# A change to a kernel

A Trainium2 kernel in Tile. Each change is traced through the code before it is run; then its result is given, and at the end why.

## The inputs

From the reference program:

~~~python
D_MODEL = 1024
BATCH = 1
SEQ = 512
DEPTH = 1
DEC_BATCH = 8
DEC_SEQ = 4
PAST_LEN = 4096
PAGE_SIZE = 128
SSD_INNER = D_MODEL
SSD_HEAD_DIM = 64
SSD_HEADS = SSD_INNER // SSD_HEAD_DIM
SSD_GROUPS = 2
SSD_STATE = 64
SSD_CONV = 4
SSD_CONV_CH = SSD_INNER + 2 * SSD_GROUPS * SSD_STATE
MLSTM_INNER = D_MODEL
MLSTM_HEADS = 4
MLSTM_HEAD_DIM = MLSTM_INNER // MLSTM_HEADS
CHUNK = 128
D_FF = ((8 * D_MODEL // 3 + 255) // 256) * 256
FFN_CONV = 3
IN_SPLITS = (SSD_INNER, SSD_CONV_CH, SSD_HEADS, MLSTM_INNER, MLSTM_INNER, MLSTM_INNER,
             2 * MLSTM_HEADS, MLSTM_INNER, 2 * D_MODEL)
N_IN = SSD_INNER + SSD_CONV_CH + SSD_HEADS + 4 * MLSTM_INNER + 2 * MLSTM_HEADS + 2 * D_MODEL
ALPHA = (2 * DEPTH) ** 0.25
BETA = (8 * DEPTH) ** -0.25
EPS = 1e-5
kernel_name = "hybrid_ssd_mlstm_convffn_step"
_first_inputs = setup_inputs
_narrow_inputs = setup_inputs
~~~

The reference program's inputs, by name, type and shape:

~~~text
x_prompt: float32 [1, 512, 1024]
x_sample: float32 [8, 4, 1024]
state_ssd: float32 [1, 8, 16, 64, 64]
state_ssd_conv: float32 [1, 8, 3, 1280]
state_mlstm_c: float32 [1, 8, 4, 256, 256]
state_mlstm_n: float32 [1, 8, 4, 256]
state_mlstm_m: float32 [1, 8, 4]
state_ffn_conv: float32 [1, 8, 2, 5632]
w_in: float32 [1, 1024, 8472]
ssd_conv_w: float32 [1, 4, 1280]
ssd_conv_b: float32 [1, 1280]
ssd_dt_bias: float32 [1, 16]
ssd_a_log: float32 [1, 16]
ssd_d: float32 [1, 16]
ssd_norm_w: float32 [1, 1024]
mlstm_gate_b: float32 [1, 8]
mlstm_norm_w: float32 [1, 1024]
w_branch_a: float32 [1, 1024, 1024]
w_branch_b: float32 [1, 1024, 1024]
w_out: float32 [1, 1024, 1024]
ln1_g: float32 [1, 1024]
ln1_b: float32 [1, 1024]
ffn_w_up: float32 [1, 1024, 5632]
ffn_conv_w: float32 [1, 3, 5632]
ffn_conv_b: float32 [1, 5632]
ffn_w_down: float32 [1, 2816, 1024]
ln2_g: float32 [1, 1024]
ln2_b: float32 [1, 1024]
~~~

## The kernel

This version passes the check below. Parts that the changes do not touch are left out, as marked.

~~~python
from contextlib import ExitStack, contextmanager
import concourse.bass as bass
import concourse.tile as tile
from concourse import mybir
from concourse._compat import with_exitstack
F32 = mybir.dt.float32
F32R = mybir.dt.float32r
BF16 = mybir.dt.bfloat16
AF = mybir.ActivationFunctionType
ALU = mybir.AluOpType
PSUM = bass.MemoryType.PSUM
T = 544
TP = 512
HF = ((0, 272), (272, 544))
NB = 8
DFF = 2816
NF = DFF // 128
ALPHA = 2.0 ** 0.25
EPS = 1e-5
BIG = 2.0 ** 100
_P = {}
_n = 0
# ... lines 23 to 29 left out
NPRM = _n
_C = {}
# ... lines 32 to 39 left out
NCON = _n
@with_exitstack
def hybrid_step(ctx: ExitStack, tc: tile.TileContext, h):
    nc = tc.nc
    V, S, G, PE = nc.vector, nc.scalar, nc.gpsimd, nc.tensor
    con = ctx.enter_context(tc.tile_pool(name="con", bufs=1))
    wp = ctx.enter_context(tc.tile_pool(name="wp", bufs=2))
    kt = ctx.enter_context(tc.tile_pool(name="kt", bufs=1))
    pmm = ctx.enter_context(tc.tile_pool(name="pmm", bufs=4, space=PSUM))
    pms = ctx.enter_context(tc.tile_pool(name="pms", bufs=4, space=PSUM))
    def xt(name, dt=F32R):
        return kt.tile([128, T], dt, tag="x", name=name, bufs=16)
    def yt(shape, name, dt=F32):
        return kt.tile(shape, dt, tag="y", name=name, bufs=32)
    def qt(shape, name, dt=F32):
        return kt.tile(shape, dt, tag="q", name=name, bufs=12)
    def mm_ps(name="mm"):
        return pmm.tile([128, 512], F32, tag="mm", name=name)
    def ps(name="ps"):
        return pms.tile([128, 512], F32, tag="ps", name=name)
    def split(hi, lo, src, scale=None):
        if scale is None:
            S.copy(hi, src)
            V.tensor_sub(lo, src, hi.bitcast(F32))
        else:
            S.activation(hi, src, AF.Copy, scale=scale)
            V.scalar_tensor_tensor(lo, src, scale, hi.bitcast(F32), ALU.mult, ALU.subtract)
    def w_tiles():
        raw = wp.tile([128, 1024], F32, tag="raw", name="wraw", bufs=3)
        wh = wp.tile([128, 1024], F32R, tag="wh", name="wh", bufs=2)
        wl = wp.tile([128, 1024], F32R, tag="wl", name="wl", bufs=2)
        return raw, wh, wl
    side = []
    def aside(pieces, rate=1):
        side.append((pieces, rate))
    def load_w(src, n=1024, share=False):
        with tc.high_priority(offset=1000000):
            out = load_w_(src, n, share)
        for _ in range(side[0][1] if side else 0):
            if next(side[0][0], None) is None:
                side.pop(0)
                break
        return out
    def flush():
        while side:
            for _ in side.pop(0)[0]:
                pass
    @contextmanager
    def behind_weights():
        with tc.issue_after(last_split[0].ins), tc.issue_after(last_split[1].ins):
            yield
    last_split = [None, None]
    def load_w_(src, n, share):
        raw, wh, wl = w_tiles()
        nc.sync.dma_start(out=raw[:, :n], in_=src)
        last_split[0] = S.copy(wh[:, :n], raw[:, :n])
        m = 768 if share else n
        last_split[1] = V.tensor_sub(wl[:, :m], raw[:, :m], wh[:, :m].bitcast(F32))
        if m < n:
            G.tensor_sub(wl[:, m:n], raw[:, m:n], wh[:, m:n].bitcast(F32))
        return wh, wl
    def gemm_k(psl, w0, w1, x, first, last, halves=(0, 1)):
        xh, xl = x
        for p, hf in zip(psl, halves):
            a, b = HF[hf]
            PE.matmul(p[:, :272], w0, xh[:, a:b], start=first, stop=False)
            PE.matmul(p[:, :272], w0, xl[:, a:b], start=False, stop=False)
        for p, hf in zip(psl, halves):
            a, b = HF[hf]
            PE.matmul(p[:, :272], w1, xh[:, a:b], start=False, stop=last)
    def gemm(srcs, X, halves=(0, 1), share=False, bank=None):
        if not isinstance(srcs, list):
            srcs = [(srcs, 8)]
        psl = [(bank or mm_ps)() for _ in halves]
        kk = 0
        for src, nk in srcs:
            wh, wl = load_w(src, nk * 128, share)
            for k in range(nk):
                c = slice(k * 128, k * 128 + 128)
                gemm_k(psl, wh[:, c], wl[:, c], X[kk], kk == 0, kk == len(X) - 1, halves)
                kk += 1
        return psl
    epsc = con.tile([128, 4], F32, name="epsc")
    V.memset(epsc[:, 0:1], EPS)
    V.memset(epsc[:, 1:2], -0.5)
    V.memset(epsc[:, 2:3], 4 * EPS)
    warm = yt([128, 128], "warm", BF16)
    V.memset(warm, 1.0)
    S.copy(epsc[:, 3:4], epsc[:, 0:1])
    pwarm = ps("pwarm")
    for i in range(32):
        PE.matmul(pwarm[:, 0:128], warm, warm, start=True, stop=True)
    X = []
    psf = [[mm_ps(), mm_ps()] for _ in range(2)] + [[ps(), ps()] for _ in range(2)]
    prm = con.tile([128, NPRM], F32, name="prm")
    cst = con.tile([128, NCON], F32, name="cst")
    for k2 in range(4):
        raw, wh, wl = w_tiles()
        for k in (2 * k2, 2 * k2 + 1):
            c = slice((k % 2) * 512, (k % 2) * 512 + 512)
            xr = yt([128, T], "xraw")
            nc.sync.dma_start(out=xr, in_=h["xT"][k])
            nc.scalar.dma_start(out=raw[:, c], in_=h["w0"][k])
            X.append((xt("xh"), xt("xl")))
            S.copy(X[k][0], xr)
            if k == 0:
                V.tensor_copy(wh[:, c], raw[:, c])
            V.tensor_sub(X[k][1], xr, X[k][0].bitcast(F32))
            if k == 0:
                V.tensor_sub(wl[:, c], raw[:, c], wh[:, c].bitcast(F32))
            else:
                split(wh[:, c], wl[:, c], raw[:, c])
            for w, part in ((wh, 0), (wh, 1), (wl, 0)):
# ... lines 153 to 161 left out
    def P(name, i=None, n=1):
        a, b = _P[name]
        return prm[:, a:b] if i is None else prm[:, a + i : a + i + n]
    def C(name):
        a, b = _C[name]
        return cst[:, a:b]
    ident = C("ident")
    sela = con.tile([128, 16], F32R, name="sela")
    V.tensor_copy(sela, C("sela"))
    selw = con.tile([128, 4], F32R, name="selw")
    V.tensor_copy(selw, C("selm"))
    selm = con.tile([128, 4], F32R, name="selm")
    V.tensor_scalar(selm, C("selm"), -1.0, None, ALU.mult)
    identb = con.tile([128, 128], BF16, name="identb")
    V.tensor_copy(identb, ident)
    mneg32 = con.tile([128, 16, 32], BF16, name="mneg32")
    V.memset(mneg32, 0.0)
    V.tensor_scalar(
        mneg32[0:32], C("tri32")[0:32].unsqueeze(1).to_broadcast([32, 16, 32]), BIG, -BIG,
        ALU.mult, ALU.add,
    )
    w1 = h["w1"]
    OFF = dict(z=0, xs=8, q=15, k=23, v=31, o=39, ga=47, gb=55)
    mixp = ExitStack()
    big = mixp.enter_context(tc.tile_pool(name="big", bufs=1))
    work = mixp.enter_context(tc.tile_pool(name="work", bufs=1))
    def w2(shape, name, dt=F32):
        return work.tile(shape, dt, tag="w2", name=name, bufs=5)
    def w4(shape, name, dt=F32):
        return work.tile(shape, dt, tag="w4", name=name, bufs=3)
    def vmt(shape, name, dt=F32):
        return work.tile(shape, dt, tag="vm", name=name, bufs=1)
    def tiny(shape, name, dt=F32):
        return work.tile(shape, dt, tag="tiny", name=name, bufs=6)
    tm = big.tile([128, 5, 128], F32, name="tm")
    mHL = big.tile([128, T], F32R, name="mHL")
    wHL = big.tile([128, T], F32R, name="wHL")
    wcb = big.tile([128, 4, 12], F32, name="wcb")
    wse = big.tile([32, 4], F32, name="wse")
    dend = big.tile([32, 16], F32, name="dend")
    mo = big.tile([36, 9], F32, name="mo")
    smp = big.tile([128, 24, 32], F32, name="smp")
    def hl(dst, src, a):
        n = a.stop - a.start
        G.memset(dst.bitcast(F32), 0.0)
        S.copy(dst[0:n], src[a])
        (V if a.start else G).tensor_sub(dst[32 : 32 + n], src[a], dst[0:n].bitcast(F32))
    R = slice(32, 36)
    def row(n, name):
        return qt([n, T], name)
    rmask = row(36, "rmask")
    nc.scalar.dma_start(out=rmask, in_=h["rmask"])
    u = row(68, "u")
    for p, (a, b) in zip(psf[0], HF):
        V.tensor_scalar(
            u[:, a:b], p[0:68, :272], P("rb")[0:68], C("sgn")[0:68], ALU.add, ALU.mult
        )
    ea, w_, lw, z0 = (row(36, n) for n in ("ea", "w_", "lw", "z0"))
    G.memset(z0, 0.0)
    V.scalar_tensor_tensor(ea, u[0:36], -1.0, u[0:36], ALU.mult, ALU.max)
    S.preload_act_table_set("natural_log_exp_and_others")
    S.activation(ea, ea, AF.Exp, scale=-1.0)
    V.tensor_scalar(w_, ea, 1.0, None, ALU.add)
    S.activation(lw, w_, AF.Ln)
    V.scalar_tensor_tensor(w_, w_, -1.0, ea, ALU.add, ALU.subtract)
    V.tensor_scalar(ea, ea, -0.5, 1.0, ALU.mult, ALU.add)
    V.tensor_mul(w_, w_, ea)
    V.scalar_tensor_tensor(w_, u[0:36], 0.0, w_, ALU.max, ALU.subtract)
    sp = lw
    V.tensor_add(sp, w_, lw)
    rt = row(128, "rt")
    G.memset(rt, 0.0)
    V.tensor_copy(rt[0:16], sp[0:16])
# ... lines 235 to 237 left out
    V.tensor_scalar(dtar[0:16], sp[0:16], arow, -1.0, ALU.mult, ALU.mult)
    acs = row(16, "acs")
    V.tensor_tensor_scan(acs, rmask[0:16], dtar[0:16], 0.0, ALU.mult, ALU.add)
    ecs = row(16, "ecs")
    S.activation(ecs, acs, AF.Exp)
    V.tensor_copy(rt[64:80], acs)
    aHL = qt([128, 288], "aHL", F32R)
    G.memset(aHL.bitcast(F32), 0.0)
    ah = qt([16, T], "ah", F32R)
    S.copy(ah, acs)
    for r in range(2):
        o = aHL[:, 0:256].rearrange("p (c t) -> p c t", c=4)
        hi, fu = (
            x[:, 0:512].rearrange("p (c r t) -> p c r t", c=4, r=2)[:, :, r] for x in (ah.bitcast(F32), acs)
        )
        G.tensor_copy(o[64 * r : 64 * r + 16], hi)
        G.tensor_sub(o[64 * r + 32 : 64 * r + 48], fu, hi)
    G.tensor_copy(aHL[0:16, 256:288], ah[:, 512:544].bitcast(F32))
    G.tensor_sub(aHL[32:48, 256:288], acs[:, 512:544], ah[:, 512:544].bitcast(F32))
    aS = aHL[:, 256:288]
    eHL = qt([128, T], "eHL", F32R)
    hl(eHL, ecs, slice(0, 16))
    lf, bcu, gr = ea, w_, u
    V.tensor_scalar(lf[R], sp[R], -1.0, None, ALU.mult)
    V.tensor_tensor_scan(bcu[R], rmask[R], lf[R], 0.0, ALU.mult, ALU.add)
    V.tensor_copy(gr[R], u[64:68])
    V.tensor_sub(gr[R], gr[R], bcu[R])
    V.tensor_copy(rt[R], gr[R])
# ... lines 266 to 269 left out
    mrow, mt, mp, wi = lw, ea, w_, z0
    V.tensor_tensor_scan(mrow[R], z0[R], gr[R], 0.0, ALU.add, ALU.max)
    hl(mHL, mrow, R)
    V.tensor_add(mt[R], bcu[R], mrow[R])
    V.tensor_scalar(mp[R, 0:128], mrow[R, 0:128], -1.0, None, ALU.mult)
    V.tensor_sub(
        mp[R, 128:512].rearrange("p (c t) -> p c t", c=3),
        mt[R, 127:511:128].unsqueeze(2).to_broadcast([4, 3, 128]),
        mrow[R, 128:512].rearrange("p (c t) -> p c t", c=3),
    )
    V.tensor_sub(
        mp[R, 512:544].rearrange("p (c t) -> p c t", c=8),
        m0.unsqueeze(2).to_broadcast([4, 8, 4]),
        mrow[R, 512:544].rearrange("p (c t) -> p c t", c=8),
    )
    S.activation(wi[R], mp[R], AF.Exp)
    hl(wHL, wi, R)
    S.activation(rt[96:100], mt[R], AF.Exp, scale=-1.0)
    V.tensor_copy(mo[R, 0:1], mt[R, 511:512])
# ... lines 289 to 316 left out
    xs = [yt([128, T], "xs") for _ in range(8)]
    def conv(j, psl):
        raw = yt([128, 571], "craw")
        G.memset(raw[:, 0:3], 0.0)
        rs_ = raw[:, 515:571].rearrange("p (b i) -> p b i", b=8)
        G.tensor_copy(rs_[:, :, 0:3], hist[:, j])
        with tc.high_priority(offset=1000000):
# ... lines 324 to 337 left out
        dst = bt if j == 8 else ct if j == 9 else xs[j]
# ... lines 339 to 364 left out
    V.tensor_copy(dend, pt[0:32, 128 : 128 + 16])
    nc.gpsimd.dma_start(out=h["o_sconv"], in_=cvo)
    gps = (slice(0, 64), slice(64, 128))
    SM = slice(512, 544)
    btok = yt([128, 4, 128], "btok")
    pb = ps("pb")
    for c in range(4):
        PE.transpose(pb[:, c * 128 : c * 128 + 128], bt[:, c * 128 : c * 128 + 128], ident)
    S.copy(btok, pb.rearrange("p (c n) -> p c n", c=4))
    cbm = yt([128, 2, 4, 64], "cbm")
    for g in range(2):
        pb = ps("pb")
        for c in range(4):
            for r in range(2):
                tk = slice(c * 128 + r * 64, c * 128 + r * 64 + 64)
                PE.matmul(
                    pb[gps[r], c * 64 : c * 64 + 64], bt[gps[g], tk], ct[gps[g], tk], start=True, stop=True
                )
        V.tensor_mul(
            cbm[:, g], pb[:, 0:256].rearrange("p (c n) -> p c n", c=4),
            C("triq").unsqueeze(1).to_broadcast([128, 4, 64]),
        )
    def ssd_pair(j):
        px = ps("px")
        for c in range(4):
            PE.transpose(px[:, c * 128 : c * 128 + 128], xs[j][:, c * 128 : c * 128 + 128], ident)
        xdt = w2([128, 4, 2, 64], "xdt")
        V.tensor_mul(
            xdt, px.rearrange("p (c i e) -> p c i e", c=4, i=2),
            tm[:, 0:4, j:16:8].unsqueeze(3).to_broadcast([128, 4, 2, 64]),
        )
        sel = yt([128, 3, 2, 64], "sel", F32R)
        S.copy(
            sel, C("selb")[:, 6 * j : 6 * j + 6].rearrange("p (z m) -> p z m", z=3).unsqueeze(3).to_broadcast(
                [128, 3, 2, 64])
        )
        sel = sel.rearrange("p z m e -> p z (m e)")
        pl = ps("pl")
        p4 = pl.rearrange("p (i c t) -> p i c t", i=2, c=4)
        for i in range(2):
            PE.matmul(
                pl[:, 256 * i : 256 * i + 256], sel[:, i], aHL[:, 0:256], start=True, stop=True
            )
        ld = yt([128, 2, 4, 64], "ld")
        for i in range(2):
            asum = tm[:, 0:4, 64 + 8 * i + j : 65 + 8 * i + j].to_broadcast([128, 4, 64])
            V.tensor_tensor(ld[:, i], p4[:, i], asum, ALU.min)
            V.tensor_sub(ld[:, i], ld[:, i], asum)
        S.activation(ld, ld, AF.Exp)
        xdw = w2([128, 4, 2, 64], "xdw")
        for i in range(2):
            G.tensor_mul(xdw[:, :, i], xdt[:, :, i], ld[:, i, :, 63:64].to_broadcast([128, 4, 64]))
        V.tensor_mul(ld, ld, cbm)
        pe_ = ps("pe")
        PE.matmul(pe_, sel[:, 2], eHL[:, 0:512], start=True, stop=True)
        ch = yt([128, 512], "ch")
        V.tensor_mul(ch[:, 64:512], pe_[:, 64:512], ct[:, 64:512])
        cd = tiny([128, 8], "cd")
        V.tensor_copy(cd, pe_[:, 63:512:64])
        pst = [ps("pst") for _ in range(2)]
        for c in range(4):
            for r in range(2):
                for i in range(2):
                    PE.matmul(
                        pst[r][gps[i], c * 64 : c * 64 + 64], btok[gps[r], c, gps[i]], xdw[gps[r], c, i],
                        start=True, stop=True,
                    )
        hv = w2([128, 8, 64], "hv")
        V.tensor_copy(hv[:, 0], pst[0][:, 0:64])
        for k in range(1, 8):
            o = (k // 2) * 64
            V.scalar_tensor_tensor(
                hv[:, k], hv[:, k - 1], cd[:, k : k + 1], pst[k % 2][:, o : o + 64], ALU.mult, ALU.add
            )
        nc.gpsimd.dma_start(out=h["o_hp"][:, j], in_=hv[:, 7])
        py = [ps("py") for _ in range(2)]
        for c in range(4):
            for r in range(2):
                for i in range(2):
                    PE.matmul(
                        py[r][gps[i], c * 64 : c * 64 + 64], xdt[gps[r], c, i], ld[gps[r], i, c],
                        start=True, stop=True,
                    )
        po = ps("po")
        for k in range(1, 8):
            tk = slice(k * 64, k * 64 + 64)
            for i in range(2):
                PE.matmul(po[gps[i], tk], hv[gps[i], k - 1], ch[gps[i], tk], start=True, stop=True)
        x4 = xs[j][:, 0:512].rearrange("p (c r t) -> p c r t", c=4, r=2)
        for r in range(2):
            V.scalar_tensor_tensor(
                x4[:, :, r], x4[:, :, r], P("dd", j), py[r][:, 0:256].rearrange("p (c t) -> p c t", c=4),
                ALU.mult, ALU.add,
            )
        V.tensor_add(xs[j][:, 64:512], xs[j][:, 64:512], po[:, 64:512])
    for j in range(8):
        ssd_pair(j)
    def ssd_samples():
        h0 = []
        for b in range(8):
            t_ = yt([128, 8, 64], "h0")
            nc.sync.dma_start(out=t_, in_=h["h0"][b])
            h0.append(t_)
        btk = tiny([32, 128], "btk")
        pb0, pb1 = ps("pb0"), ps("pb1")
        PE.transpose(pb0[0:32, 0:128], bt[:, SM], ident)
        for g in range(2):
            PE.matmul((pb0, pb1)[g][0:32, 128:160], bt[gps[g], SM], ct[gps[g], SM], start=True, stop=True)
        S.copy(btk, pb0[0:32, 0:128])
        cb_ = tiny([32, 2, 32], "cbs")
        for g in range(2):
            V.tensor_mul(cb_[:, g], (pb0, pb1)[g][0:32, 128:160], C("tri32")[0:32])
        xdt = w4([32, 8, 2, 64], "xdts")
        for q in range(2):
            px = ps("px")
            for j in range(4):
                PE.transpose(px[0:32, j * 128 : j * 128 + 128], xs[4 * q + j][:, SM], ident)
            for i in range(2):
                V.tensor_mul(
                    xdt[:, 4 * q : 4 * q + 4, i],
                    px[0:32].rearrange("p (j i e) -> p j i e", j=4, i=2)[:, :, i],
                    tm[0:32, 4, 8 * i + 4 * q : 8 * i + 4 * q + 4].unsqueeze(2).to_broadcast([32, 4, 64]),
                )
        acm = yt([128, 16, 32], "acm", F32R)
        V.tensor_mul(
            acm, aS.bitcast(F32).unsqueeze(1).to_broadcast([128, 16, 32]),
            sela.bitcast(F32).unsqueeze(2).to_broadcast([128, 16, 32]),
        )
        sd = yt([128, 16, 32], "sd", F32R)
        V.tensor_scalar(
            sd, sela.bitcast(F32).unsqueeze(2).to_broadcast([128, 16, 32]), -1.0, None, ALU.mult
        )
        on = yt([128, 128], "on", F32R)
# ... lines 498 to 502 left out
        p3 = pl.rearrange("p (h t) -> p h t", h=16)
        PE.matmul(p3, on, acm, start=True, stop=False)
        PE.matmul(p3, am, sd, start=False, stop=False)
        PE.matmul(p3, identb, mneg32, start=False, stop=True)
        ld = yt([32, 16, 32], "lds")
        S.activation(ld, p3[0:32], AF.Exp)
        for g in range(2):
            V.tensor_mul(
                ld[:, 8 * g : 8 * g + 8], ld[:, 8 * g : 8 * g + 8],
                cb_[:, g].unsqueeze(1).to_broadcast([32, 8, 32]),
            )
        xw = w4([128, 2, 8, 64], "xw", F32R)
        for i in range(2):
            t_ = yt([32, 8, 64], "xdws")
            V.tensor_mul(
                t_, xdt[:, :, i], dend[:, 8 * i : 8 * i + 8].unsqueeze(2).to_broadcast([32, 8, 64])
            )
            S.copy(xw[0:32, i], t_)
            S.copy(xw[32:64, i], t_)
            V.tensor_sub(xw[64:96, i], t_, xw[0:32, i].bitcast(F32))
            V.tensor_sub(xw[96:128, i], t_, xw[0:32, i].bitcast(F32))
        bst = tiny([128, 128], "bst", F32R)
        S.copy(bst[0:32], btk)
        S.copy(bst[64:96], btk)
        V.tensor_sub(bst[32:64], btk, bst[0:32].bitcast(F32))
        V.tensor_sub(bst[96:128], btk, bst[0:32].bitcast(F32))
        btm = {}
        for g in range(2):
            for q in range(2):
                t_ = yt([128, 4, 128], "btm", F32R)
                G.memset(t_[:, :, gps[1 - g]].bitcast(F32), 0.0)
                V.tensor_mul(
                    t_[:, :, gps[g]], bst[:, gps[g]].bitcast(F32).unsqueeze(1).to_broadcast([128, 4, 64]),
                    C("bm")[:, 4 * q : 4 * q + 4].unsqueeze(2).to_broadcast([128, 4, 64]),
                )
                btm[g, q] = t_
        cs = [tiny([128, 32], "cs", F32R) for _ in range(2)]
        split(cs[0], cs[1], ct[:, SM])
        cm = []
        for q in range(2):
            t_ = yt([128, 4, 128], "cm", F32R)
            G.memset(t_.bitcast(F32), 0.0)
            for part in range(2):
                for g in range(2):
                    o = 64 * part + 32 * g
                    V.tensor_mul(
                        t_[gps[g], :, o : o + 32],
                        cs[part][gps[g]].bitcast(F32).unsqueeze(1).to_broadcast([64, 4, 32]),
                        C("bmq")[gps[g], 128 * q : 128 * q + 128].rearrange("p (b t) -> p b t", b=4),
                    )
            cm.append(t_)
        eg = tiny([16, 2, 2, 32], "eg")
        V.tensor_mul(
            eg, ecs[:, SM].unsqueeze(1).unsqueeze(1).to_broadcast([16, 2, 2, 32]),
            C("g2")[0:16].unsqueeze(1).unsqueeze(3).to_broadcast([16, 2, 2, 32]),
        )
        ee = tiny([16, 8, 8], "ee")
        V.tensor_mul(
            ee, ecs[:, 515:544:4].unsqueeze(1).to_broadcast([16, 8, 8]),
            C("m8")[0:16].unsqueeze(2).to_broadcast([16, 8, 8]),
        )
        pe_ = ps("pe")
        PE.matmul(pe_[:, 0:8], eg.rearrange("p a g t -> p (a g t)"), C("m8")[0:16], start=True, stop=True)
        PE.matmul(
            pe_[:, 8:72].rearrange("p (k b) -> p k b", k=8), C("selg")[0:16], ee, start=True, stop=True
        )
        cd = tiny([128, 72], "cds")
        V.tensor_copy(cd, pe_[:, 0:72])
        cde = cd[:, 8:72].rearrange("p (k b) -> p k b", k=8)
        po = ps("po")
        for b in range(8):
            hh_, hl_ = yt([128, 512], "hh", F32R), yt([128, 512], "hl", F32R)
            f = h0[b].rearrange("p k e -> p (k e)")
            split(hh_, hl_, f)
            for m_, st in ((hh_, b == 0), (hl_, False)):
                PE.matmul(po, cm[b // 4][:, b % 4], m_, start=st, stop=b == 7 and not st and m_ is hl_)
            pst = ps("pst")
            for g in range(2):
                PE.matmul(
                    pst, btm[g, b // 4][:, b % 4], xw[:, g].rearrange("p k e -> p (k e)"),
                    start=g == 0, stop=g == 1,
                )
            G.tensor_mul(h0[b], h0[b], cde[:, :, b : b + 1].to_broadcast([128, 8, 64]))
            V.tensor_add(f, f, pst)
            nc.gpsimd.dma_start(out=h["o_hs"][b], in_=h0[b])
        yo = yt([128, 8, 64], "yo")
        V.tensor_mul(
            yo, po.rearrange("p (k e) -> p k e", k=8), cd[:, 0:8].unsqueeze(2).to_broadcast([128, 8, 64])
        )
        py = ps("py")
        rg = C("rg").rearrange("p (g t) -> p g t", g=2)
        for j in range(8):
            for i in range(2):
                o = py[gps[i], j * 32 : j * 32 + 32]
                PE.matmul(o, xdt[:, j, i], ld[:, 8 * i + j], start=j == 0, stop=False)
        for j in range(8):
            for i in range(2):
                o = py[gps[i], j * 32 : j * 32 + 32]
                PE.matmul(o, yo[:, j], rg[:, i], start=False, stop=j == 7)
        for j in range(8):
            V.scalar_tensor_tensor(
                xs[j][:, SM], xs[j][:, SM], P("dd", j), py[:, j * 32 : j * 32 + 32], ALU.mult, ALU.add
            )
    ssd_samples()
    def qkv_head(hd):
        out = []
        for s in range(3):
            for d in range(2):
                j = 2 * hd + d
                psl = gemm(w1[OFF["qkv"[s]] + j], X)
                t_ = qt([128, T], "qkv"[s])
                for p, (a, b) in zip(psl, HF):
                    S.copy(t_[:, a:b], p[:, :272])
                G.tensor_copy(smp[:, 8 * s + j], t_[:, SM])
                out.append(t_)
        return out[0:2], out[2:4], out[4:6]
    heads = [qkv_head(hd) for hd in range(2)]
    sq = yt([128, T], "sqsum")
    Y = []
    for j in range(8):
        psl = gemm(w1[OFF["z"] + j], X)
        tz = yt([128, T], "tz")
        for p, (a, b) in zip(psl, HF):
            S.activation(tz[:, a:b], p[:, :272], AF.Tanh, scale=0.5)
            V.scalar_tensor_tensor(tz[:, a:b], tz[:, a:b], 1.0, p[:, :272], ALU.add, ALU.mult)
        V.tensor_mul(xs[j], xs[j], tz)
        if j == 0:
            S.activation(sq, xs[j], AF.Square)
        else:
            s2 = yt([128, T], "sq2")
            S.activation(s2, xs[j], AF.Square)
            G.tensor_add(sq, sq, s2)
        yh, yl = yt([128, T], "yh", F32R), yt([128, T], "yl", F32R)
        split(yh, yl, xs[j], scale=P("nw", j))
        Y.append((yh, yl))
    rsa = big.tile([128, T], F32, name="rsa")
    for i, (a, b) in enumerate(HF):
        pq = ps("pq")
        PE.matmul(pq[:, :272], C("mean"), sq[:, a:b], start=True, stop=True)
        S.activation(rsa[:, a:b], pq[:, :272], AF.Ln, bias=epsc[:, 2:3])
    S.activation(rsa, rsa, AF.Exp, scale=-0.5)
    hmt = []
    def o_gate(js):
        for j in js:
            psl = gemm(w1[OFF["o"] + j], X)
            t_ = yt([128, T], "hmt")
            for p, (a, b) in zip(psl, HF):
                S.activation(t_[:, a:b], p[:, :272], AF.Tanh, scale=0.5)
            V.tensor_scalar(t_, t_, 1.0, P("mw", j), ALU.add, ALU.mult)
            hmt.append(t_)
# ... lines 653 to 734 left out
        def product(p, terms):
            for i, ((ah, al), (bh, bl)) in enumerate(terms):
                last = i == len(terms) - 1
                PE.matmul(p, ah, bh, start=i == 0, stop=False)
                PE.matmul(p, ah, bl, start=False, stop=False)
                PE.matmul(p, al, bh, start=False, stop=last)
# ... lines 741 to 904 left out
    def branch_a(j):
        pg = gemm(w1[OFF["ga"] + j], X)
        t_ = yt([128, T], "av")
        for p, (a, b) in zip(pg, HF):
            S.activation(t_[:, a:b], p[:, :272], AF.Tanh, scale=0.5)
        V.scalar_tensor_tensor(t_, t_, 1.0, rsa, ALU.add, ALU.mult)
        pa = gemm(h["wa"][j], Y)
        for p, (a, b) in zip(pa, HF):
            V.tensor_mul(t_[:, a:b], t_[:, a:b], p[:, :272])
        av.append(t_)
    aside(mlstm_head(0, *heads[0]), 2)
    o_gate(range(6))
    flush()
    for hd in (1, 2):
        aside(mlstm_head(hd, *heads[hd]), 2)
        heads.append(qkv_head(hd + 1))
        flush()
    aside(mlstm_head(3, *heads[3]), 3)
    aside(mlstm_samples(), 2)
    o_gate(range(6, 8))
    for j in range(8):
        branch_a(j)
    gb = []
    def gate_b(j):
        pg = gemm(w1[OFF["gb"] + j], X)
        t_ = qt([128, T], "gb")
        for p, (a, b) in zip(pg, HF):
            ins = S.activation(t_[:, a:b], p[:, :272], AF.Tanh, scale=0.5)
        gb.append(t_)
        return ins
    gate_b(0)
    gate_b(1)
    gate_b(2)
    flush()
    H = []
    for j in range(8):
        hh, hl_ = yt([128, T], "hh", F32R), yt([128, T], "hl", F32R)
        split(hh, hl_, hmt[j], scale=0.5)
        H.append((hh, hl_))
    M = []
    for j in range(8):
        if j < 5:
            last_tanh = gate_b(j + 3)
        if j == 1:
            xres = [qt([128, T], "xres") for _ in range(8)]
            for k in range(8):
                nc.gpsimd.dma_start(out=xres[k], in_=h["xT"][k])
        t_ = gb[j]
        pb = gemm(h["wb"][j], H)
        for p, (a, b) in zip(pb, HF):
            V.scalar_tensor_tensor(t_[:, a:b], t_[:, a:b], 1.0, p[:, :272], ALU.add, ALU.mult)
        V.tensor_add(t_, t_, av[j])
        mh, ml = yt([128, T], "mh", F32R), yt([128, T], "ml", F32R)
        split(mh, ml, t_, scale=0.5)
# ... lines 959 to 961 left out
    fp = ffn.enter_context(tc.tile_pool(name="fp", bufs=1))
    def ft(shape, name):
        return fp.tile(shape, F32, tag="fw", name=name, bufs=12)
    def lt(name, bufs):
        return fp.tile([128, 272], F32, tag=name, name=name, bufs=bufs)
    table = "natural_log_exp_and_others"
    class Norm:
        def __init__(self, r, hf, emit, sums, n):
            self.n = n
            self.r, self.hf, self.emit = r, hf, emit
            self.split = emit is emit1
            self.sum, self.sq = (t[:, slice(*HF[hf])] for t in sums)
        def before(self, k):
            if k >= self.n:
                V.scalar_tensor_tensor(self.r[k], self.r[k], ALPHA, self.neg, ALU.mult, ALU.add)
        def tile(self, k, p):
            if k < self.n:
                V.scalar_tensor_tensor(self.r[k], self.r[k], ALPHA, p, ALU.mult, ALU.add)
                if k == 0:
                    G.tensor_copy(self.sum, self.r[0])
                else:
                    G.tensor_add(self.sum, self.sum, self.r[k])
                if k == self.n - 1:
                    self.centre()
            else:
                V.tensor_add(self.r[k], self.r[k], p)
                self.late(k)
        def centre(self):
            c = ps("pcen")[:, :272]
            PE.matmul(c, C("ones"), self.sum, start=True, stop=True)
            self.neg = self.sum
            V.tensor_scalar(self.neg, c, -1.0 / (128 * self.n), None, ALU.mult)
            for k in range(self.n):
                V.tensor_add(self.r[k], self.r[k], self.neg)
                s = self.sq if k == 0 else lt("lsq", 2)
                S.activation(s, self.r[k], AF.Square)
                if k:
                    G.tensor_add(self.sq, self.sq, s)
        def late(self, k):
            s = lt("lsq", 2)
            S.activation(s, self.r[k], AF.Square)
            if k == self.n:
                self.dl, self.va = ps("pdel")[:, :272], ps("pvar")[:, :272]
            PE.matmul(self.dl, C("mean"), self.r[k], start=k == self.n, stop=k == 7)
            if k < 7:
                G.tensor_add(self.sq, self.sq, s)
            else:
                PE.matmul(self.va, C("mean"), self.sq, start=True, stop=False)
                PE.matmul(self.va, C("mean"), s, start=False, stop=True)
# ... lines 1011 to 1029 left out
        def finish_aside(self, n):
            def pieces():
                it = self.finish(n)
                while True:
                    with behind_weights():
                        if next(it, None) is None:
                            return
                    yield 1
            aside(pieces())
        def finish_now(self):
            for _ in self.finish(8):
                pass
    JW, JD = 1, 7
    X1 = [(xt("x1h"), xt("x1l")) for _ in range(8)]
    def emit1(k, hf, x, rs):
        b = P("b1", k)
        V.scalar_tensor_tensor(x, x, P("g1", k), rs, ALU.mult, ALU.mult)
        hi, lo = (t[:, slice(*HF[hf])] for t in X1[k])
        S.activation(hi, x, AF.Identity, bias=b)
        V.scalar_tensor_tensor(lo, x, b, hi.bitcast(F32), ALU.add, ALU.subtract)
    def in_order(product, ln, n):
        for j in range(n):
            product(ln, j)
        for j in range(n, 8):
            product(ln[:1], j)
        ln[0].finish_aside(2 if n < 3 else 4)
        for j in range(n, 8):
            product(ln[1:], j)
        flush()
    def wo(lns, j):
        for ln in lns:
            ln.before(j)
        psl = gemm(h["wo"][j], M, [ln.hf for ln in lns], len(lns) == 1)
        for ln, p in zip(lns, psl):
            ln.tile(j, p[:, :272])
# ... lines 1065 to 1069 left out
    fh = fp.tile([128, 44, 8, 2], F32, name="fh")
    nc.gpsimd.dma_start(out=fh, in_=h["fconv"])
    fo = fp.tile([128, 44, 18], F32, name="fo")
    def up_raw(j):
        raw = ft([128, 562], "fraw")
        G.memset(raw[:, 0:2], 0.0)
        G.tensor_copy(raw[:, 514:562].rearrange("p (b i) -> p b i", b=8)[:, :, 0:2], fh[:, j])
        return raw
    def up_a(raw, p):
        S.copy(raw[:, 2:274], p[:, :272])
    def up_b(raw, p, j):
        rs_ = raw[:, 514:562].rearrange("p (b i) -> p b i", b=8)
        S.copy(raw[:, 274:514], p[:, :240])
        S.copy(rs_[:, :, 2:6], p[:, 240:272].rearrange("p (b i) -> p b i", b=8))
        G.tensor_copy(fo[:, j, 0:2], raw[:, 512:514])
        G.tensor_copy(fo[:, j, 2:18].rearrange("p (b i) -> p b i", b=8), rs_[:, :, 4:6])
# ... lines 1086 to 1089 left out
        for t in range(1, 3):
            V.scalar_tensor_tensor(
                acc[:, 0:560], raw[:, t : t + 560], P("fw", 3 * j + t), acc[:, 0:560], ALU.mult, ALU.add
            )
        return acc
    HS = []
    def up_out(gate, val):
        ins = S.activation(gate[:, 0:560], gate[:, 0:560], AF.Silu)
        hp = ft([128, T], "hp")
        V.tensor_mul(hp[:, 0:512], gate[:, 0:512], val[:, 0:512])
        sv = [x[:, 514:562].rearrange("p (b i) -> p b i", b=8)[:, :, 0:4] for x in (gate, val)]
        V.tensor_mul(hp[:, 512:544].rearrange("p (b i) -> p b i", b=8), sv[0], sv[1])
        new = qt if len(HS) < 6 else yt
        hi, lo = new([128, T], "fh_", F32R), new([128, T], "fl_", F32R)
        split(hi, lo, hp)
        HS.append((hi, lo))
        return ins
    NA = 3
    raws = {}
    ln[1].finish_aside(2)
    for f in range(NA):
        for j in (f, f + NF):
            raws[j] = up_raw(j)
            up_a(raws[j], gemm(h["wu"][j], X1, (0,), True)[0])
    flush()
    for f in range(NF):
        accs = []
        for j in (f, f + NF):
            if f < NA:
                accs.append(up_b(raws[j], gemm(h["wu"][j], X1, (1,), True)[0], j))
            else:
                psl = gemm(h["wu"][j], X1)
                raw = up_raw(j)
                up_a(raw, psl[0])
                accs.append(up_b(raw, psl[1], j))
        last_silu = up_out(*accs)
    nc.gpsimd.dma_start(out=h["o_fconv"], in_=fo)
    r2 = [[ft([128, 2, 272], "r2") for _ in range(4)] for _ in range(2)]
    def emit2(k, hf, x, rs):
        g, b = P("g2", k), P("b2", k)
        if k < 6:
            V.scalar_tensor_tensor(x, x, g, rs, ALU.mult, ALU.mult)
            S.activation(x, x, AF.Identity, bias=b)
        else:
            G.tensor_mul(x, x, rs)
            V.tensor_scalar(x, x, g, b, ALU.mult, ALU.add)
        if k % 2:
            nc.sync.dma_start(out=h["o_y"][hf, k // 2], in_=r2[hf][k // 2])
    def down(lns, j):
        srcs = [(h["wd"][j, :, 0:1024], 8), (h["wd"][j, :, 1024:2048], 8), (h["wd"][j, :, 2048:2816], 6)]
        for ln in lns:
            x = [t[:, slice(*HF[ln.hf])].bitcast(F32) for t in X1[j]]
            G.tensor_add(ln.r[j], x[0], x[1])
            ln.before(j)
        psl = gemm(srcs, HS, [ln.hf for ln in lns], len(lns) == 1)
        for ln, p in zip(lns, psl):
            ln.tile(j, p[:, :272])
# ... lines 1147 to 1156 left out
    def put(name, a):
        lo, hi = _C[name]
        a = np.asarray(a, np.float32)
        assert a.shape[1] == hi - lo, name
        c[: a.shape[0], lo:hi] = a
# ... lines 1162 to 1187 left out
_OUTS = {
# ... lines 1189 to 1191 left out
def kernel(**inputs):
# ... lines 1193 to 1198 left out
    def blocks(w):
        K, N = w.shape
        return np.ascontiguousarray(
            w.reshape(K // 128, 128, N // 128, 128).transpose(2, 1, 0, 3).reshape(N // 128, 128, K)
        )
    def chan(v):
        return v.reshape(-1, 128).T
# ... lines 1206 to 1218 left out
    w0 = np.concatenate([small, xbc[:, 1024:], xbc[:, :128]], 1)
# ... lines 1220 to 1227 left out
    def put(name, val):
        lo, hi = _P[name]
        prm[: val.shape[0], lo:hi] = val
# ... lines 1231 to 1268 left out
    for name, arr in d.items():
        arrays[f"in_{name}"] = arr
        hd[name] = nc.dram_tensor(f"in_{name}", arr.shape, F32, kind="ExternalInput").ap()
    for name, shape in _OUTS.items():
        hd[name] = nc.dram_tensor(f"out_{name}", shape, F32, kind="ExternalOutput").ap()
# ... lines 1274 to 1297 left out
~~~

## The check

Each version is built for the chip and then run in the instruction-level simulator with its race detector on. The run must end, and the outputs must be finite and agree with the reference within bounds. A version can fail by a data race, a semaphore race, a deadlock, NaN or inf, wrong values, a read of memory that it has not written, or a refusal by the build. The simulator fills memory that was never written with NaN and refuses most reads of bytes that still belong to an earlier tile. Tile gives a tile its slot at its first write; tiles of one tag take their slots in the order in which the code first writes them, while other ready work may be reordered; a deadlock over slots is found when the kernel is built.

## Change 1, to the kernel above

~~~diff
--- before.py
+++ after.py
@@ -50,7 +50,7 @@
     def xt(name, dt=F32R):
         return kt.tile([128, T], dt, tag="x", name=name, bufs=16)
     def yt(shape, name, dt=F32):
-        return kt.tile(shape, dt, tag="y", name=name, bufs=32)
+        return kt.tile(shape, dt, tag="y", name=name, bufs=31)
     def qt(shape, name, dt=F32):
         return kt.tile(shape, dt, tag="q", name=name, bufs=12)
     def mm_ps(name="mm"):
@@ -98,26 +98,28 @@
         if m < n:
             G.tensor_sub(wl[:, m:n], raw[:, m:n], wh[:, m:n].bitcast(F32))
         return wh, wl
-    def gemm_k(psl, w0, w1, x, first, last, halves=(0, 1)):
-        xh, xl = x
+    def gemm_k(psl, w, xs, first, last, halves):
         for p, hf in zip(psl, halves):
             a, b = HF[hf]
-            PE.matmul(p[:, :272], w0, xh[:, a:b], start=first, stop=False)
-            PE.matmul(p[:, :272], w0, xl[:, a:b], start=False, stop=False)
-        for p, hf in zip(psl, halves):
-            a, b = HF[hf]
-            PE.matmul(p[:, :272], w1, xh[:, a:b], start=False, stop=last)
+            for i, x in enumerate(xs):
+                PE.matmul(
+                    p[:, :272], w, x[:, a:b], start=first and i == 0, stop=last and i == len(xs) - 1
+                )
     def gemm(srcs, X, halves=(0, 1), share=False, bank=None):
         if not isinstance(srcs, list):
             srcs = [(srcs, 8)]
         psl = [(bank or mm_ps)() for _ in halves]
-        kk = 0
+        k0 = 0
         for src, nk in srcs:
             wh, wl = load_w(src, nk * 128, share)
-            for k in range(nk):
-                c = slice(k * 128, k * 128 + 128)
-                gemm_k(psl, wh[:, c], wl[:, c], X[kk], kk == 0, kk == len(X) - 1, halves)
-                kk += 1
+            for w, low in ((wh, False), (wl, True)):
+                for k in range(nk):
+                    xh, xl = X[k0 + k]
+                    gemm_k(
+                        psl, w[:, k * 128 : k * 128 + 128], (xh,) if low else (xh, xl),
+                        k0 + k == 0 and not low, k0 + k == len(X) - 1 and low, halves,
+                    )
+            k0 += nk
         return psl
     epsc = con.tile([128, 4], F32, name="epsc")
     V.memset(epsc[:, 0:1], EPS)
@@ -196,16 +198,18 @@
     tm = big.tile([128, 5, 128], F32, name="tm")
     mHL = big.tile([128, T], F32R, name="mHL")
     wHL = big.tile([128, T], F32R, name="wHL")
+    aHL = big.tile([128, 288], F32R, name="aHL")
+    eHL = big.tile([128, TP], F32R, name="eHL")
     wcb = big.tile([128, 4, 12], F32, name="wcb")
     wse = big.tile([32, 4], F32, name="wse")
     dend = big.tile([32, 16], F32, name="dend")
     mo = big.tile([36, 9], F32, name="mo")
     smp = big.tile([128, 24, 32], F32, name="smp")
-    def hl(dst, src, a):
+    def hl(dst, src, a, m=T):
         n = a.stop - a.start
         G.memset(dst.bitcast(F32), 0.0)
-        S.copy(dst[0:n], src[a])
-        (V if a.start else G).tensor_sub(dst[32 : 32 + n], src[a], dst[0:n].bitcast(F32))
+        S.copy(dst[0:n], src[a, 0:m])
+        (V if a.start else G).tensor_sub(dst[32 : 32 + n], src[a, 0:m], dst[0:n].bitcast(F32))
     R = slice(32, 36)
     def row(n, name):
         return qt([n, T], name)
@@ -241,9 +245,8 @@
     ecs = row(16, "ecs")
     S.activation(ecs, acs, AF.Exp)
     V.tensor_copy(rt[64:80], acs)
-    aHL = qt([128, 288], "aHL", F32R)
     G.memset(aHL.bitcast(F32), 0.0)
-    ah = qt([16, T], "ah", F32R)
+    ah = row(16, "ah").bitcast(F32R)
     S.copy(ah, acs)
     for r in range(2):
         o = aHL[:, 0:256].rearrange("p (c t) -> p c t", c=4)
@@ -255,8 +258,9 @@
     G.tensor_copy(aHL[0:16, 256:288], ah[:, 512:544].bitcast(F32))
     G.tensor_sub(aHL[32:48, 256:288], acs[:, 512:544], ah[:, 512:544].bitcast(F32))
     aS = aHL[:, 256:288]
-    eHL = qt([128, T], "eHL", F32R)
-    hl(eHL, ecs, slice(0, 16))
+    hl(eHL, ecs, slice(0, 16), TP)
+    ecS = big.tile([16, 32], F32, name="ecS")
+    G.tensor_copy(ecS, ecs[:, 512:544])
     lf, bcu, gr = ea, w_, u
     V.tensor_scalar(lf[R], sp[R], -1.0, None, ALU.mult)
     V.tensor_tensor_scan(bcu[R], rmask[R], lf[R], 0.0, ALU.mult, ALU.add)
@@ -384,7 +388,8 @@
             cbm[:, g], pb[:, 0:256].rearrange("p (c n) -> p c n", c=4),
             C("triq").unsqueeze(1).to_broadcast([128, 4, 64]),
         )
-    def ssd_pair(j):
+    pairs = {}
+    def ssd_a(j):
         px = ps("px")
         for c in range(4):
             PE.transpose(px[:, c * 128 : c * 128 + 128], xs[j][:, c * 128 : c * 128 + 128], ident)
@@ -405,6 +410,8 @@
             PE.matmul(
                 pl[:, 256 * i : 256 * i + 256], sel[:, i], aHL[:, 0:256], start=True, stop=True
             )
+        pe_ = ps("pe")
+        PE.matmul(pe_, sel[:, 2], eHL, start=True, stop=True)
         ld = yt([128, 2, 4, 64], "ld")
         for i in range(2):
             asum = tm[:, 0:4, 64 + 8 * i + j : 65 + 8 * i + j].to_broadcast([128, 4, 64])
@@ -415,12 +422,13 @@
         for i in range(2):
             G.tensor_mul(xdw[:, :, i], xdt[:, :, i], ld[:, i, :, 63:64].to_broadcast([128, 4, 64]))
         V.tensor_mul(ld, ld, cbm)
-        pe_ = ps("pe")
-        PE.matmul(pe_, sel[:, 2], eHL[:, 0:512], start=True, stop=True)
         ch = yt([128, 512], "ch")
         V.tensor_mul(ch[:, 64:512], pe_[:, 64:512], ct[:, 64:512])
         cd = tiny([128, 8], "cd")
         V.tensor_copy(cd, pe_[:, 63:512:64])
+        pairs[j] = xdt, ld, xdw, ch, cd
+    def ssd_b(j):
+        xdt, ld, xdw, ch, cd = pairs[j]
         pst = [ps("pst") for _ in range(2)]
         for c in range(4):
             for r in range(2):
@@ -429,14 +437,6 @@
                         pst[r][gps[i], c * 64 : c * 64 + 64], btok[gps[r], c, gps[i]], xdw[gps[r], c, i],
                         start=True, stop=True,
                     )
-        hv = w2([128, 8, 64], "hv")
-        V.tensor_copy(hv[:, 0], pst[0][:, 0:64])
-        for k in range(1, 8):
-            o = (k // 2) * 64
-            V.scalar_tensor_tensor(
-                hv[:, k], hv[:, k - 1], cd[:, k : k + 1], pst[k % 2][:, o : o + 64], ALU.mult, ALU.add
-            )
-        nc.gpsimd.dma_start(out=h["o_hp"][:, j], in_=hv[:, 7])
         py = [ps("py") for _ in range(2)]
         for c in range(4):
             for r in range(2):
@@ -445,25 +445,43 @@
                         py[r][gps[i], c * 64 : c * 64 + 64], xdt[gps[r], c, i], ld[gps[r], i, c],
                         start=True, stop=True,
                     )
-        po = ps("po")
+        hv = yt([128, 8, 64], "hv")
+        V.tensor_copy(hv[:, 0], pst[0][:, 0:64])
         for k in range(1, 8):
-            tk = slice(k * 64, k * 64 + 64)
-            for i in range(2):
-                PE.matmul(po[gps[i], tk], hv[gps[i], k - 1], ch[gps[i], tk], start=True, stop=True)
+            o = (k // 2) * 64
+            V.scalar_tensor_tensor(
+                hv[:, k], hv[:, k - 1], cd[:, k : k + 1], pst[k % 2][:, o : o + 64], ALU.mult, ALU.add
+            )
+        nc.gpsimd.dma_start(out=h["o_hp"][:, j], in_=hv[:, 7])
         x4 = xs[j][:, 0:512].rearrange("p (c r t) -> p c r t", c=4, r=2)
         for r in range(2):
             V.scalar_tensor_tensor(
                 x4[:, :, r], x4[:, :, r], P("dd", j), py[r][:, 0:256].rearrange("p (c t) -> p c t", c=4),
                 ALU.mult, ALU.add,
             )
+        pairs[j] = hv, ch
+    def ssd_c(j):
+        hv, ch = pairs.pop(j)
+        po = ps("po")
+        for k in range(1, 8):
+            tk = slice(k * 64, k * 64 + 64)
+            for i in range(2):
+                PE.matmul(po[gps[i], tk], hv[gps[i], k - 1], ch[gps[i], tk], start=True, stop=True)
         V.tensor_add(xs[j][:, 64:512], xs[j][:, 64:512], po[:, 64:512])
-    for j in range(8):
-        ssd_pair(j)
+    def ssd_pairs():
+        for j in range(10):
+            if j > 1:
+                ssd_c(j - 2)
+            if j < 8:
+                ssd_a(j)
+            if 0 < j < 9:
+                ssd_b(j - 1)
+            yield 1
     def ssd_samples():
         h0 = []
-        for b in range(8):
+        def load():
             t_ = yt([128, 8, 64], "h0")
-            nc.sync.dma_start(out=t_, in_=h["h0"][b])
+            nc.gpsimd.dma_start(out=t_, in_=h["h0"][len(h0)])
             h0.append(t_)
         btk = tiny([32, 128], "btk")
         pb0, pb1 = ps("pb0"), ps("pb1")
@@ -485,6 +503,7 @@
                     px[0:32].rearrange("p (j i e) -> p j i e", j=4, i=2)[:, :, i],
                     tm[0:32, 4, 8 * i + 4 * q : 8 * i + 4 * q + 4].unsqueeze(2).to_broadcast([32, 4, 64]),
                 )
+        yield 1
         acm = yt([128, 16, 32], "acm", F32R)
         V.tensor_mul(
             acm, aS.bitcast(F32).unsqueeze(1).to_broadcast([128, 16, 32]),
@@ -511,6 +530,7 @@
                 ld[:, 8 * g : 8 * g + 8], ld[:, 8 * g : 8 * g + 8],
                 cb_[:, g].unsqueeze(1).to_broadcast([32, 8, 32]),
             )
+        yield 1
         xw = w4([128, 2, 8, 64], "xw", F32R)
         for i in range(2):
             t_ = yt([32, 8, 64], "xdws")
@@ -521,6 +541,7 @@
             S.copy(xw[32:64, i], t_)
             V.tensor_sub(xw[64:96, i], t_, xw[0:32, i].bitcast(F32))
             V.tensor_sub(xw[96:128, i], t_, xw[0:32, i].bitcast(F32))
+        yield 1
         bst = tiny([128, 128], "bst", F32R)
         S.copy(bst[0:32], btk)
         S.copy(bst[64:96], btk)
@@ -536,6 +557,9 @@
                     C("bm")[:, 4 * q : 4 * q + 4].unsqueeze(2).to_broadcast([128, 4, 64]),
                 )
                 btm[g, q] = t_
+        load()
+        load()
+        yield 1
         cs = [tiny([128, 32], "cs", F32R) for _ in range(2)]
         split(cs[0], cs[1], ct[:, SM])
         cm = []
@@ -553,12 +577,12 @@
             cm.append(t_)
         eg = tiny([16, 2, 2, 32], "eg")
         V.tensor_mul(
-            eg, ecs[:, SM].unsqueeze(1).unsqueeze(1).to_broadcast([16, 2, 2, 32]),
+            eg, ecS.unsqueeze(1).unsqueeze(1).to_broadcast([16, 2, 2, 32]),
             C("g2")[0:16].unsqueeze(1).unsqueeze(3).to_broadcast([16, 2, 2, 32]),
         )
         ee = tiny([16, 8, 8], "ee")
         V.tensor_mul(
-            ee, ecs[:, 515:544:4].unsqueeze(1).to_broadcast([16, 8, 8]),
+            ee, ecS[:, 3:32:4].unsqueeze(1).to_broadcast([16, 8, 8]),
             C("m8")[0:16].unsqueeze(2).to_broadcast([16, 8, 8]),
         )
         pe_ = ps("pe")
@@ -569,8 +593,12 @@
         cd = tiny([128, 72], "cds")
         V.tensor_copy(cd, pe_[:, 0:72])
         cde = cd[:, 8:72].rearrange("p (k b) -> p k b", k=8)
+        load()
+        yield 1
         po = ps("po")
         for b in range(8):
+            if len(h0) < 8:
+                load()
             hh_, hl_ = yt([128, 512], "hh", F32R), yt([128, 512], "hl", F32R)
             f = h0[b].rearrange("p k e -> p (k e)")
             split(hh_, hl_, f)
@@ -585,6 +613,7 @@
             G.tensor_mul(h0[b], h0[b], cde[:, :, b : b + 1].to_broadcast([128, 8, 64]))
             V.tensor_add(f, f, pst)
             nc.gpsimd.dma_start(out=h["o_hs"][b], in_=h0[b])
+            yield 1
         yo = yt([128, 8, 64], "yo")
         V.tensor_mul(
             yo, po.rearrange("p (k e) -> p k e", k=8), cd[:, 0:8].unsqueeze(2).to_broadcast([128, 8, 64])
@@ -603,7 +632,6 @@
             V.scalar_tensor_tensor(
                 xs[j][:, SM], xs[j][:, SM], P("dd", j), py[:, j * 32 : j * 32 + 32], ALU.mult, ALU.add
             )
-    ssd_samples()
     def qkv_head(hd):
         out = []
         for s in range(3):
@@ -616,7 +644,10 @@
                 G.tensor_copy(smp[:, 8 * s + j], t_[:, SM])
                 out.append(t_)
         return out[0:2], out[2:4], out[4:6]
+    aside(ssd_pairs(), 1)
+    aside(ssd_samples(), 3)
     heads = [qkv_head(hd) for hd in range(2)]
+    flush()
     sq = yt([128, T], "sqsum")
     Y = []
     for j in range(8):
@@ -938,7 +969,8 @@
     flush()
     H = []
     for j in range(8):
-        hh, hl_ = yt([128, T], "hh", F32R), yt([128, T], "hl", F32R)
+        new = w4 if j == 7 else yt
+        hh, hl_ = new([128, T], "hh", F32R), new([128, T], "hl", F32R)
         split(hh, hl_, hmt[j], scale=0.5)
         H.append((hh, hl_))
     M = []
@@ -1100,7 +1132,8 @@
         sv = [x[:, 514:562].rearrange("p (b i) -> p b i", b=8)[:, :, 0:4] for x in (gate, val)]
         V.tensor_mul(hp[:, 512:544].rearrange("p (b i) -> p b i", b=8), sv[0], sv[1])
         new = qt if len(HS) < 6 else yt
-        hi, lo = new([128, T], "fh_", F32R), new([128, T], "fl_", F32R)
+        hi = new([128, T], "fh_", F32R)
+        lo = new([128, T], "fl_", F32R) if len(HS) < NF - 1 else fp.tile([128, T], F32R, name="fl_")
         split(hi, lo, hp)
         HS.append((hi, lo))
         return ins
~~~

### Trace

1. Hunks in order.
- `yt`: tag "y" goes from 32 to 31 slots.
- `gemm_k`/`gemm`: all high-weight products of a source come first, then all low-weight ones. Tag "mm" banks, `wh`, `wl`.
- `big`: `aHL` [128,288] and `eHL` [128,512] arrive. `hl` gains `m=T`.
- `ah` becomes `row(16,"ah").bitcast(F32R)`. The q allocations of `aHL` and `eHL` go, and `ecS` [16,32] is added.
- `ssd_pair` splits into `ssd_a`, `ssd_b`, `ssd_c`. `pe_` moves earlier and `hv` moves from "w2" to "y".
- `ssd_pairs` and `ssd_samples` become generators. The `h0` loads become staged and go through gpsimd.
- The calls move to `aside(...)` around two `qkv_head` calls, followed by `flush()`.
- `H[7]` uses "w4". The last `fl_` comes from `fp`.

2. `gemm` accumulation with 8 blocks. At k=0 high, start = `first and i == 0` holds only for xh, once per half, and each half has its own bank. Then xl follows, then k=1..7, then low k=0..7 with start False. Stop is set at low k=7. Terms: wh·xh, wh·xl, wl·xh for each k, which is the former sum in another order. For `down`, k0 runs 0, 8, 16 with nk 8, 8, 6. Start is at 0 high only, and stop at 16+5=21=len-1 low. No second start clears the bank's bits. `wh[:, k*128:...]` stays within 1024 columns. With `share`, G writes `wl[:, 768:]`, and k=6,7 low read it as a tracked dependency. Arithmetic holds.

3. `hl`. With `m=TP`, `src[a, 0:512]` is [16,512] and matches `dst[0:16]`. With the default, `src[R, 0:544]` is the whole row. The G `memset` zeroes all of `eHL` first, so the unused partitions are finite for the matmul `sel[:, 2]` by `eHL`. That matmul is 512 columns, one bank. The old code read `eHL[:, 0:512]`, so the values are equal.

4. `ah`. `S.copy(ah, acs)` writes through the F32R view; later reads use `ah.bitcast(F32)`. `row` gives an F32 tile with 544 columns, so the width is equal. `ah` feeds only G copies and subtractions, never a matmul. The matmul operand `aHL` is F32R in `big` and is written as before by the same G lines.

5. `ecS`. It is written from `ecs[:, 512:544]` after the Exp. Old `ecs[:, SM]` is the whole `ecS`. Old `ecs[:, 515:544:4]` is columns 515, 519, ..., 543, which is `ecS[:, 3:32:4]` = 3, 7, ..., 31, eight of them. Names and bytes match.

6. Do heads starve on "q"? Two heads take 6 each = 12 of 12 slots. Formerly `ecs`, `aHL` and `eHL` were read by the samples, so they had to be dead before the heads. Now the deferred pieces read `big` tiles (such as `aS`, `ecS`, `tm`, `dend`) and y tiles, and none of the printed q tiles. The last printed q readers (`hl`, the `ecS` copy, `mo`) come before the asides. The tags of `bt`, `ct` and `hist` are left out. Even with `bt` in q, the pieces that free it need no head output and could be scheduled first.

7. Side order. `load_w` steps `side[0]` only. Twelve gemms: calls 1–10 take the ten yields of `ssd_pairs`. Call 11 gets None and pops. Call 12 steps `ssd_samples` three times. `flush` drains the rest before the z loop multiplies `xs[j]`. So no pair or sample result is missed before `V.tensor_mul(xs[j], xs[j], tz)`.

8. `ssd_pairs` by hand. j=0: a(0). j=1: a(1), b(0). j=2: c(0), a(2), b(1). j=7: c(5), a(7), b(6). j=8: c(6), b(7). j=9: c(7). Each b follows its a, and each c follows its b. `pairs[j]` holds five values for b and two for c. `px` transposes `xs[j]` in a, before b scales it by dd and before c adds `po`, as formerly.

9. Slots in the pairs. "w2": a(j) adds `xdt`, `xdw` while those of j-1 live, 4 of 5; those of j-2 ended in b(j-2), one trip back. "tiny": two `cd` of 6. "ps": a uses `px`, `pl`, `pe_`; b uses `pst`×2 and `py`×2, exactly 4. Is there a cycle? `pst` and `py` need only tiles made by a, and `btok`, made before the pairs. `hv` reads `pst` and releases both, then x4 releases `py`, and the next `po` takes a free bank. Nothing that frees a bank waits on a later bank. The two row groups still write separate banks (`pst[r]`, `py[r]`); in `po`, row group i writes partitions `gps[i]`, with start=True on disjoint columns and no later accumulation. PSUM bank rules are as before, by the Trainium skill's PSUM page: `first_mm` clears bits, not data.

10. Samples. `load` runs 2+1 times before the loop and at b=0..4: 3+5=8 tiles. At b the tile `h0[b]` exists, since at b=0 four are loaded. The index `len(h0)` runs 0..7. `o_hs` stores and loads share the gpsimd queue but touch different DRAM tensors; slot reuse is tracked by completion semaphore. y peak: xs 8, bt, ct, lds, btm 4, cm 2, h0 about 4, hh/hl a few pairs: below 31. `po` stays live over the loop with `pst` in the three other banks. "tiny": btk, cbs, bst, cs×2, eg are six; `ee` takes any slot free by then, btk being dead after `bst`. That sequence is unchanged. Lines 498–502 are left out.

11. y in the gated branches, with 31 slots. `Y` holds 16, `hmt` 8, `av` up to 8: 32. At `branch_a(7)` the slots are full with 16+8+7=31 when the tanh wants `av[7]`. Is this a deadlock? What frees a slot is the last matmul of `gemm(h["wa"][7], Y)`. That gemm reads Y and the weights, and writes two other mm banks (pg holds 2 of 4, pa takes 2). It needs nothing from `av[7]`. The matmuls and the weight splits are other ready work and may go ahead; then Y tiles die, `av[7]` gets a slot, and the final multiply reads pg's result and pa. No cycle, only a delay. Aside pieces' y tiles do not feed wa's gemm. The y use inside mlstm pieces is left out.

12. H and M. H: at j=7, av 8 + hmt 1 + H 14 = 23 in y, plus two in "w4". The w4 slot is at least 4096 B (`xdts`), so 2176 B fits; three slots exist and `flush()` ended the side work. M: after `t_ += av[j]`, H 14 + av (7-j) + M 2(j+1) = 23+j while H is live, at most 29, since H's last reads come before `M[7]` is written. By the same count the old all-y form would be 31, and the w4 move takes two tiles off it. H lives until the last wb gemm, whose matmuls wait on no M tile. The closing of `mixp` lies in left-out lines 959–961, after the last reads.

13. HS. 22 pairs = 44 tiles. Six pairs in q = 12; sixteen pairs = 32, minus the last low = 31 in y. Condition: `len(HS) < NF - 1` fails at len 21 only, so exactly one `fp` tile is made, 2176 B. The y tag gave up a slot of at least 2284 B (`craw`, 571 columns). FFN space does not grow. The tile has an explicit name and is written by `split` before `down` reads it.

14. Space in the mixer. `big` grows by 1152+2048+128=3328 B, y shrinks by 2284 B: about 1 KiB more. The total cannot be formed since parts are left out. This is the open risk for a build refusal.

15. Weighing. The arithmetic of gemm and of the recurrence is unchanged, each new name is written before it is read, and the slot counts taken above close at 31 except `av[7]`, which reordering resolves. The riskiest access is the first write of `av[7]`, closed by `pa = gemm(h["wa"][j], Y)` not depending on it. After that comes the kilobyte in the mixer. The forecast is a pass.

Verdict before the run: it passes the check (chance of passing: 77 in 100).

### Result

The version passed the check. It also gave the right result on a Trainium2 chip.

## Why change 1 passed

A near version deadlocked:

~~~text
DeadlockException: Deadlock detected!
Tile fl__12130 (needed by I-12132, InstTensorTensor from kernel.py::63) is waiting for a slot of tag 'y' of pool 'kt' (bufs=31); all of that tag's slots are held by fh__10113, fh__10257, fh__10401, fh__10545, fh__10689, fh__10833, fh__10977, fh__11121, fh__11265, fh__11409, fh__11553, fh__11697, fh__11841, fh__11985, fh__12129, fh__9969, fl__10114, fl__10258, fl__10402, fl__10546, fl__10690, fl__10834, fl__10978, fl__11122, fl__11266, fl__11410, fl__11554, fl__11698, fl__11842, fl__11986, fl__9970.
[cut]
~~~

From that version to this one:

~~~diff
--- before.py
+++ after.py
@@ -1133,5 +1133,6 @@
         V.tensor_mul(hp[:, 512:544].rearrange("p (b i) -> p b i", b=8), sv[0], sv[1])
         new = qt if len(HS) < 6 else yt
-        hi, lo = new([128, T], "fh_", F32R), new([128, T], "fl_", F32R)
+        hi = new([128, T], "fh_", F32R)
+        lo = new([128, T], "fl_", F32R) if len(HS) < NF - 1 else fp.tile([128, T], F32R, name="fl_")
         split(hi, lo, hp)
         HS.append((hi, lo))
~~~

The tightest place is the feed-forward store `HS`. It keeps 22 pairs. Six pairs take the 12 slots of tag "q", so 16 pairs, 32 tiles, would fall on tag "y", which the change cuts to `bufs=31`.

None of them can be released early. Every `down` product reads all of `HS`, so the last reader of each stored tile follows a matmul that needs the final pair. If the final low tile waits for a "y" slot, it waits on its own consumers.

The line that keeps this right is `lo = new([128, T], "fl_", F32R) if len(HS) < NF - 1 else fp.tile([128, T], F32R, name="fl_")`. At `len(HS)` equal to 21 it takes the low tile from `fp`, which leaves 16 high and 15 low tiles in "y".

The near version lacked only that choice. Its message shows `fl__12130` waiting while 16 `fh_` and 15 `fl_` tiles hold all 31 slots.

`av[7]` is different. `Y`, `hmt` and seven `av` tiles fill 31 slots, but `gemm(h["wa"][j], Y)` can finish without `av[7]` and then releases `Y`. For `H[7]`, `new = w4 if j == 7 else yt` holds the peak of the `M` loop at 29.

The rule comes from the message and the code: a slot is freed only after its tile's last access.

The trace in hindsight. The forecast was right. Step 13 decided it: 44 tiles, 12 in "q", 32 left, one moved, 31 in "y". The message lists the same 16 and 15 tiles. At least two details were false, and neither of these touches the verdict. Step 6 says that the samples formerly read `eHL`, but the printed reader is `ssd_pair`; the samples read `ecs` and, through `aS`, `aHL`. Step 11 says that the last matmul of `gemm(h["wa"][7], Y)` frees the slot, but the first low tile of `Y` has its last read at k=0 of that gemm's high-weight pass, so a slot comes free earlier. The recounts agree: twelve side calls in step 7, 3+5=8 loads in step 10, 31 before `av[7]` in step 11, 23+j in step 12, and 3328 B against 2284 B in step 14. Steps 6, 10, 11, 12 and 14 rested partly on left-out lines. The pass settles their doubts about slots and space for this build. Step 13 left unsaid why the 32nd tile would deadlock rather than wait, as `av[7]` does: no `HS` tile can be released before `down` has read the last pair.

To carry over. When a change cuts a tag's `bufs`, count the tiles alive together in every phase that uses the tag. Where the count exceeds the slots, check whether every holder's last reader depends on the waiting tile (deadlock) or at least one does not (delay).
